# A change to a kernel

A Trainium2 kernel in raw Bass. Each change is traced through the code before it is run; then its result is given, and at the end why.

## The inputs

From the reference program:

~~~python
D_MODEL = 2048
BATCH = 1
SEQ = 256
DEPTH = 2
DIFF_HEADS = 8
DIFF_QK_DIM = 64
DIFF_V_DIM = 128
DIFF_WIDTH = DIFF_HEADS * DIFF_V_DIM
MLA_HEADS = 8
MLA_Q_RANK = 512
MLA_KV_RANK = 512
MLA_NOPE_DIM = 128
MLA_ROPE_DIM = 64
MLA_V_DIM = 128
MLA_WIDTH = MLA_HEADS * MLA_V_DIM
MIX_WIDTH = DIFF_WIDTH + MLA_WIDTH
IN_SIZES = (
    DIFF_HEADS * 2 * DIFF_QK_DIM,
    DIFF_HEADS * 2 * DIFF_QK_DIM,
    DIFF_WIDTH,
    DIFF_WIDTH,
    MLA_Q_RANK,
    MLA_KV_RANK,
    MLA_ROPE_DIM,
    MLA_WIDTH,
)
IN_WIDTH = sum(IN_SIZES)
ROPE_THETA = 10000.0
NUM_BUCKETS = 32
MAX_DISTANCE = 128
BLOCK_Q = 128
EPS = 1e-6
NEG_INF = -1e30
DEPTH_2 = 1
SSM_HEAD_DIM = 64
SSM_HEADS = D_MODEL // SSM_HEAD_DIM
D_SSM = SSM_HEADS * SSM_HEAD_DIM
SSM_GROUPS = 8
HEADS_PER_GROUP = SSM_HEADS // SSM_GROUPS
D_STATE = 128
CONV_WIDTH = 4
SSD_CHUNK = 128
D_XBC = D_SSM + 2 * SSM_GROUPS * D_STATE
ATT_HEAD_DIM = 128
ATT_HEADS = D_MODEL // ATT_HEAD_DIM
D_ATT = ATT_HEADS * ATT_HEAD_DIM
def setup_inputs(seed=0):
    out = dict(first_inputs(seed))
    for name, value in second_inputs(seed + 1).items():
        if name != "x":
            out[name + "_2"] = value
    return out
def setup_inputs(seed=0):
    import zlib
    import numpy as np
    out = dict(_drawn_inputs(seed))
    spreads = {}
    factors = {'diff_subln_g': 5.012, 'mla_q_norm_g': 8.0, 'mla_kv_norm_g': 8.0, 'conv_b_2': 5.491}
    for name, (base, spread) in spreads.items():
        noise = np.random.default_rng([zlib.crc32(name.encode()), seed]).standard_normal(out[name].shape)
        drawn = base * np.exp(spread * noise) if base else spread * noise
        out[name] = __import__('jax').numpy.asarray(drawn.astype(out[name].dtype))
    for name, factor in factors.items():
        out[name] = (out[name] * factor).astype(out[name].dtype)
    return out
~~~

## The kernel

This version passes the check below. Parts that the changes do not touch are left out, as marked.

~~~python
import math
from contextlib import ExitStack, contextmanager
import concourse.bass as bass
from concourse import mybir
F32 = mybir.dt.float32
F32R = mybir.dt.float32r
ALU = mybir.AluOpType
ACT = mybir.ActivationFunctionType
ET = mybir.EngineType
AX = mybir.AxisListType
P = 128
D = 2048
S = 256
T = S // P
DEPTH = 2
UNIT = 512
KC = 2
CHUNK = KC * UNIT
RING = 4
KT = D // P
UC = KT // KC
# ... lines 22 to 24 left out
DH, DQK, DV = 8, 64, 128
MH, NOPE, ROPE, MV = 8, 128, 64, 128
QR = KVR = 512
W_IN = 6208
SH, SG, HPG, SN = 32, 8, 4, 128
HD = 64
# ... lines 31 to 40 left out
B_PRE, B_MLP, B_SSM, B_CW, B_CB, B_DTB, B_AL, B_DS = 0, 16, 32, 48, 176, 208, 240, 272
B_N = 304
class Mark:
    def __init__(self, sem, n, frames):
        self.sem, self.n, self.frames = sem, n, frames
class Marks:
    def __init__(self, nc, plan):
        self.nc, self.plan, self.stack = nc, plan, []
        self.count, self.named = {}, {}
        self.eng = {"pe": nc.tensor, "act": nc.scalar, "dve": nc.vector, "pool": nc.gpsimd,
                    "sp": nc.sync}
        self.handle = {}
    def add(self, name, handle, start=0):
        self.handle[name], self.count[name] = handle, start
    def stride(self, frame, sem):
        return self.plan.get((frame, sem), 0)
    @contextmanager
    def loop(self, name, n, carry=()):
        for eng, names in carry:
            for m in names:
                if m in self.named:
                    self.wait(eng, self.named[m])
        start = dict(self.count)
        with self.nc.Fori(0, n, engines=(ET.PE, ET.Activation, ET.DVE, ET.Pool)) as i:
            frame = {"name": name, "var": i, "n": n, "live": True, "marks": {}}
            self.stack.append(frame)
            yield i
            self.stack.pop()
            frame["live"] = False
        for s in self.count:
            self.plan[(name, s)] = self.count[s] - start[s]
            self.count[s] = start[s] + n * (self.count[s] - start[s])
        for k, m in frame["marks"].items():
            self.plan[(name, "last", k)] = (m.sem, m.n)
    def done(self, ins, sem, name=None, by=1):
        ins.then_inc(self.handle[sem], by)
        self.count[sem] += by
        return self.keep(name, Mark(sem, self.count[sem], list(self.stack)))
    def keep(self, name, m):
        if name:
            self.named[name] = m
            for f in self.stack:
                f["marks"][name] = m
        return m
    def value(self, sem, n, frames, back=None):
        v = n
        for f in frames:
            st = self.stride(f["name"], sem)
            if f["live"]:
                k = f["var"]
                v = v + (k * st if st else 0)
                if f is back:
                    assert not self.plan.get("real") or n - st > 0, (sem, n, st)
# ... lines 94 to 97 left out
    def wait_value(self, eng, sem, v, alone=True):
        self.eng[eng].wait_ge(self.handle[sem], v)
        if alone and not isinstance(v, int):
            self.eng[eng].sem_inc(self.handle["holder_" + eng])
    def wait(self, eng, m):
        if m is not None:
            self.wait_value(eng, m.sem, self.value(m.sem, m.n, m.frames))
    def wait_last(self, eng, name):
# ... lines 106 to 110 left out
        last = self.plan.get((f["name"], "last", name))
        if last is None:
            return self.wait(eng, self.named.get(name))
        sem, n = last
        self.wait_value(eng, sem, self.value(sem, n, list(self.stack), back=f))
def build(nc, plan, x, layer_c, w_in, w_uq, w_ukv, w_out, rel_table, block_c, rows_c, w_in_2,
          w_out_2, w_up, w_down, c_ident, c_tri, c_mask, c_bucket, c_rope, out):
    with ExitStack() as ctx:
        def sb(name, shape, dt=F32):
            return ctx.enter_context(nc.sbuf_tensor(name, shape, dt))
        def sem(name):
            return ctx.enter_context(nc.semaphore(name))
        M = Marks(nc, plan)
        pe, act, dve, pool, sp = nc.tensor, nc.scalar, nc.vector, nc.gpsimd, nc.sync
        wait, done, last, keep = M.wait, M.done, M.wait_last, M.keep
        raw = sb("raw", [P, RING, CHUNK])
        w_hi = sb("w_hi", [P, RING, CHUNK], F32R)
        w_lo = sb("w_lo", [P, RING, CHUNK], F32R)
        a_hi = sb("a_hi", [P, KT, S], F32R)
        a_lo = sb("a_lo", [P, KT, S], F32R)
        b_hi = sb("b_hi", [P, 2 * GT, S], F32R)
        b_lo = sb("b_lo", [P, 2 * GT, S], F32R)
        xres = sb("xres", [P, T, D])
        ident = sb("ident", [P, P])
# ... lines 135 to 139 left out
        bc = sb("bc", [P, B_N])
        ARENA = 21 * 1024
        arena = sb("arena", [P, ARENA])
        stat = sb("stat", [P, 128])
        def cut(at, *shape):
            n = 1
            for v in shape:
                n *= v
            assert at + n <= ARENA, (at, n)
            ap = arena[:, at:at + n]
            if len(shape) == 2:
                return ap.rearrange("p (a b) -> p a b", b=shape[1])
            if len(shape) == 3:
                return ap.rearrange("p (a b c) -> p a b c", b=shape[1], c=shape[2])
            return ap
        pg = ctx.enter_context(nc.psum_tensor("pg", [P, 2, 2, 512], F32))
        pa = ctx.enter_context(nc.psum_tensor("pa", [P, 4, 512], F32))
        bias_dram = nc.dram_tensor("bias_scratch", (P, DH, 512), F32, kind="Internal").ap()
        for e in ("pe", "act", "dve", "pool"):
            M.add(e, sem(f"progress_{e}"), CREDIT)
            M.eng[e].sem_inc(M.handle[e], CREDIT)
        for e in ("pe", "act", "dve", "pool", "sp"):
            M.handle["holder_" + e] = sem(f"holder_{e}")
        landed = [sem(f"landed{s}") for s in range(RING)]
        M.add("rounded", sem("rounded"))
        M.add("split", sem("split"), RING)
        dve.sem_inc(M.handle["split"], RING)
        M.add("used", sem("used"))
        M.count["unit"] = 0
        M.add("out_a", sem("out_a"), 2)
        M.add("out_v", sem("out_v"), 2)
        act.sem_inc(M.handle["out_a"], 2)
# ... lines 172 to 177 stand in the diff
        def stream():
            c = [0]
            def load(src, n, k, base):
                s = c[0] % RING
                num = base + c[0]
                M.wait_value("sp", "split", num + 1)
                dst = raw[:, s, 0:k * n].rearrange("p (k n) -> p k n", k=k)
                sp.dma_start(dst, src.rearrange("(k p) n -> p k n", p=P)).then_inc(landed[s], 32)
# ... lines 186 to 194 left out
            with sp.Fori(0, DEPTH) as l:
# ... lines 196 to 205 left out
                def low_rank(w, c0, cn, h0, hn):
                    for j in range(2):
                        s = c[0] % RING
                        M.wait_value("sp", "split", lb + c[0] + 1)
                        for k in range(KC):
                            dst = raw[:, s, k * UNIT:(k + 1) * UNIT].rearrange("p (h c) -> p h c", h=hn)
                            r0 = (j * KC + k) * P
                            sp.dma_start(dst, w[r0:r0 + P, h0:h0 + hn, c0:c0 + cn]).then_inc(
# ... lines 214 to 255 left out
            for j in range(RING):
                s = (c[0] + j) % RING
                M.wait_value("sp", "split", c[0] + j + 1)
                sp.dma_start(raw[:, s, :].rearrange("p (k n) -> p k n", k=KC),
                             w_down[0:KC * P, 0:UNIT].rearrange("(k p) n -> p k n", p=P)).then_inc(
# ... lines 261 to 264 left out
        def split_next():
            s = M.count["rounded"] % RING
            M.count[f"landed{s}"] += 32
            M.wait_value("act", f"landed{s}", here(f"landed{s}"), alone=False)
            if chunk_no[0]:
                M.wait_value("act", "used", here("used"), alone=False)
            done(act.copy(w_hi[:, s, :], raw[:, s, :]), "rounded")
            M.wait_value("dve", "rounded", here("rounded"), alone=False)
# ... lines 273 to 275 left out
        def host(steps):
            hosted["at"], hosted["steps"] = 0, steps
            for f in steps.get(-1, ()):
                f()
        def multiply(emit):
            s = M.count["used"] % RING
            M.wait_value("pe", "split", here("used") + RING + 1, alone=False)
# ... lines 283 to 288 left out
        def column_chunk(s, k0, par, first, final, a0):
            ins = None
            for kk in range(KC):
                for f in range(4):
                    wh = w_hi[:, s, kk * UNIT + f * P:kk * UNIT + (f + 1) * P]
                    wl = w_lo[:, s, kk * UNIT + f * P:kk * UNIT + (f + 1) * P]
                    o = pg[:, par, f // 2, (f % 2) * S:(f % 2 + 1) * S]
                    ah, al = a_hi[:, a0 + k0 + kk, :], a_lo[:, a0 + k0 + kk, :]
                    for n, (l, r) in enumerate(((wh, ah), (wh, al), (wl, ah))):
                        ins = pe.matmul(o, l, r, start=(first and kk == 0 and f % 2 == 0 and n == 0),
# ... lines 299 to 304 stand in the diff
                wh, wl = w_hi[:, s, kk * n:(kk + 1) * n], w_lo[:, s, kk * n:(kk + 1) * n]
                for t in range(T):
                    ah = (act_hi or a_hi)[:, a0 + k0 + kk, t * P:(t + 1) * P]
                    al = (act_lo or a_lo)[:, a0 + k0 + kk, t * P:(t + 1) * P]
                    for m, (l, r) in enumerate(((ah, wh), (ah, wl), (al, wh))):
                        ins = pe.matmul(pg[:, par, t, 0:n], l, r,
                                        start=(first and kk == 0 and m == 0),
                                        stop=(final and kk == kc - 1 and m == 2))
            return ins
        def unit(kind, evac, chunks=UC, a0=0, n=UNIT, kc=KC, hi=None, lo=None, after=None):
            par = M.count["unit"] % 2
            M.wait_value("pe", "out_a", here("unit") + 1)
            M.wait_value("pe", "out_v", here("unit") + 1)
            for j in range(chunks):
# ... lines 319 to 324 stand in the diff
                multiply(emit)
            M.count["unit"] += 1
            complete = Mark("used", M.count["used"], list(M.stack))
            wait("act", complete)
            wait("dve", complete)
            a, v = evac(par)
            done(v, "out_v")
            done(a or after(), "out_a")
# ... lines 333 to 341 left out
        def fence(engines=("pe", "act", "dve", "pool"), on=("pe", "act", "dve", "pool"), gemm=True):
            for e in engines:
                for o in on + (("used", "out_a", "out_v") if gemm else ()):
                    M.wait_value(e, o, here(o))
        def rstd(ss, dst, width):
            n = ss.shape[1]
            m = done(dve.tensor_scalar(ss, ss, 1.0 / width, EPS, ALU.mult, ALU.add), "dve")
            wait("pool", m)
            return done(pool.tensor_tensor(dst, ss, cvals[:, 1:2].to_broadcast([P, n]), ALU.pow), "pool")
        def transposer(src, a0, gain=None, diag=None, banks=(0, 1, 2, 3), free=None):
            def turn(kp):
                b = banks[kp % len(banks)]
                last("pe", f"bank{b}")
                for kk in range(2):
                    for t in range(T):
                        k = 2 * kp + kk
                        o = pa[:, b, kk * S + t * P:kk * S + (t + 1) * P]
                        if diag is None:
                            ins = pe.transpose(o, src(t)[:, k * P:(k + 1) * P], ident[:, :])
                        else:
                            ins = pe.matmul(o, src(t)[:, k * P:(k + 1) * P], diag(t), start=True,
                                            stop=True)
                m = done(ins, "pe")
                wait("act", m)
                wait("dve", m)
                if free:
                    free(kp)
                if gain is None:
                    dst_h = a_hi[:, a0 + 2 * kp:a0 + 2 * kp + 2, :]
                    dst_l = a_lo[:, a0 + 2 * kp:a0 + 2 * kp + 2, :]
                    ps = pa[:, b, :].rearrange("p (k s) -> p k s", k=2)
                    h = done(act.copy(dst_h, ps), "act")
                    wait("dve", h)
                    return done(dve.tensor_tensor(dst_l, ps, dst_h.bitcast(F32), ALU.subtract), "dve",
                                f"bank{b}")
                for kk in range(2):
                    k = 2 * kp + kk
                    h = done(act.activation(a_hi[:, a0 + k, :], pa[:, b, kk * S:(kk + 1) * S], ACT.Copy,
                                            scale=gain[:, k:k + 1]), "act")
                wait("dve", h)
                for kk in range(2):
                    k = 2 * kp + kk
                    m = done(dve.scalar_tensor_tensor(a_lo[:, a0 + k, :], pa[:, b, kk * S:(kk + 1) * S],
                                                      gain[:, k:k + 1], a_hi[:, a0 + k, :].bitcast(F32),
                                                      ALU.mult, ALU.subtract), "dve", f"bank{b}")
                return m
            return turn
        def feed(turn, n, ahead=3):
            marks = {}
            def bring(kp):
                marks[kp] = turn(kp)
            steps = {k: [] for k in range(-1, n)}
            for kp in range(n):
                steps[max(kp - ahead, -1)].append(lambda kp=kp: bring(kp))
            for kp in range(n):
                steps[kp - 1].append(lambda kp=kp: wait("pe", marks[kp]))
            return steps
        def square_sums(srcs, tmps, ss):
            for i, (src, tmp) in enumerate(zip(srcs, tmps)):
                if i % 2 == 0:
                    a = done(act.activation(tmp, src, ACT.Square, accum_out=ss[:, i:i + 1]), "act")
                else:
# ... lines 404 to 423 stand in the diff
                last("pool", "scored")
                last("pool", "maxed")
                box["staged"] = stage()
            def score_step():
# ... lines 428 to 441 left out
                for mm in range(maps):
                    for i, (a, b, _) in enumerate(ROWS):
                        k = 2 * mm + i
                        m = done(act.activation(sc[e][:, mm, a:b], sc[e][:, mm, a:b], ACT.Exp,
                                                bias=neg[:, k:k + 1], accum_out=den[:, k:k + 1]), "act")
# ... lines 447 to 449 left out
            def turn_step():
                wait("pe", box["weighed"])
                last("pe", "pt_copied")
                for b in range(3):
                    ins = pe.transpose(pa[:, 2, b * P:(b + 1) * P], box["tile"][:, b * P:(b + 1) * P],
                                       ident[:, :])
                m = done(ins, "pe", f"turned{e}")
                wait("act", m)
                last("act", "applied")
                box["pt"] = done(act.copy(pt, pa[:, 2, 0:3 * P]), "act", "pt_copied")
# ... lines 460 to 466 stand in the diff
                m = done(pe.matmul(o[:, 1, :], pt[:, 2 * P:3 * P], v(1), start=False, stop=True), "pe",
                         "applied")
                if turned is not None:
                    last("dve", "out_turned")
# ... lines 471 to 483 stand in the diff
            steps = {-1: [heads[0][0]]}
            for i, (h, when) in enumerate(zip(heads, at)):
                for rank, slot in enumerate(when, 1):
                    fs = steps.setdefault(slot, [])
# ... lines 488 to 495 left out
        bias = cut(19456, DH, S)
        vec = cut(1024, DH, 512)
        diags = cut(18176, 4, P)
        rope = sb("rope", [P, T, 2, ROPE])
        vecs = bias_dram.rearrange("p h j -> (p h j)")
        skew = bass.AP(tensor=vecs.tensor, offset=vecs.offset + P - 1,
                       ap=[[DH * 512 - 1, P], [512, DH], [1, S]])
        for dst, src in ((bucket[0:33, :], c_bucket), (table[0:32, :], rel_table)):
            act.dma_start(dst, src).then_inc(M.handle["ld_table"], 16)
        M.count["ld_table"] = 2 * 16
        sp.dma_start(ident[:, :], c_ident).then_inc(M.handle["ld_x"], 16)
        for t in range(T):
            sp.dma_start(xres[:, t, :], x[t * P:(t + 1) * P, :]).then_inc(M.handle["ld_x"], 16)
        M.count["ld_x"] = 3 * 16
        for dst, src in ((tri[:, :], c_tri), (masks[:, :, :], c_mask), (bc[:, :], block_c),
                         (rope[:, :, :, :], c_rope)):
            act.dma_start(dst, src).then_inc(M.handle["ld_const"], 16)
# ... lines 513 to 516 left out
        M.wait_value("pe", "ld_table", M.count["ld_table"])
        wait("pe", m_tab)
        vmarks = {}
        for h in range(DH):
            if h >= 4:
                wait("pe", vmarks[h - 4])
            m = done(pe.matmul(pa[:, h % 4, :], table[0:33, h:h + 1].to_broadcast([33, P]),
                               bucket[0:33, :], start=True, stop=True), "pe")
# ... lines 525 to 536 stand in the diff
        for e in ("act", "dve"):
            wait(e, m)
        tok = cut(0, T, 8 * UNIT)
        qkT = cut(8 * 1024, 16, S)
# ... lines 541 to 546 stand in the diff
        q_s, k_s, b_st = (cut(16640 + S * i, S) for i in range(3))
        sc = [cut(17408, 2, 3 * P), cut(14 * 1024, 2, 3 * P)]
        w_s = cut(18176, 3 * P)
        pt_s = cut(18560, 3 * P)
# ... lines 551 to 562 stand in the diff
            for e in ("act", "dve"):
                M.wait_value(e, "ld_layer", here("ld_layer"))
            for i in range(2):
                m = done(dve.tensor_tensor_reduce(lamt[:, i, :], lc[:, C_LAM + 128 * i:C_LAM + 128 * i + 64],
                                                  lc[:, C_LAM + 128 * i + 64:C_LAM + 128 * i + 128], 1.0,
# ... lines 568 to 577 left out
            for i in range(4):
                unit("col", copy_cols(lambda half: qkT[:, 4 * i + 2 * half:4 * i + 2 * half + 2, :]))
            host({})
            for e in ("act", "dve", "pool"):
                M.wait_value(e, "ld_bias", M.count["ld_bias"])
                M.wait_value(e, "ld_const", M.count["ld_const"])
# ... lines 584 to 592 stand in the diff
            fence(("dve",))
            for t in range(T):
                za = tok[:, t, 1024:2048].rearrange("p (h v) -> p h v", h=DH)
                g = lc[:, C_SUB:C_SUB + DV].unsqueeze(1).to_broadcast([P, DH, DV])
                m = done(dve.scalar_tensor_tensor(za, za, lc[:, C_INIT + 1:C_INIT + 2], g,
                                                  ALU.mult, ALU.mult), "dve")
            wait("dve", m)
            def diff_head(h, e):
# ... lines 601 to 604 left out
                def score():
                    for mm in range(2):
                        r = slice(mm * DQK, (mm + 1) * DQK)
                        pe.matmul(pa[:, mm, 0:P], q_s[r, 0:P], k_s[r, 0:P], start=True, stop=True)
                        ins = pe.matmul(pa[:, mm, P:3 * P], q_s[r, P:S], k_s[r, 0:S], start=True,
# ... lines 610 to 625 left out
                def finish(_, o, rec, m, rm):
                    ss, rs = stat[:, 80:82], stat[:, 82:84]
# ... lines 628 to 635 left out
                    for t in range(T):
                        m = done(dve.scalar_tensor_tensor(og[:, t, :], o[:, t, :], rs[:, t:t + 1],
                                                          tok[:, t, bass.ds(h * DV + 1024, DV)],
                                                          ALU.mult, ALU.mult), "dve")
                    return m
# ... lines 641 to 647 stand in the diff
                for e in range(2):
                    unit("row", copy_rows(lambda t: tok[:, t, bass.ds(u * (2 * UNIT) + (2048 + e * UNIT),
                                                                      UNIT)]))
            host({})
            fence()
            norm_diag([tok[:, t, 2048 + UNIT * i:2048 + UNIT * (i + 1)] for i in range(2) for t in range(T)],
                      [tmp[:, t, UNIT * i:UNIT * (i + 1)] for i in range(2) for t in range(T)], QR)
# ... lines 655 to 661 stand in the diff
            host(steps)
            unit("row", copy_rows(lambda t: tok[:, t, 2048:2048 + UNIT]), chunks=2, a0=0)
            host({})
            fence(("dve",), on=())
# ... lines 666 to 688 left out
            def turn_roped():
# ... lines 690 to 696 left out
                for t in range(T):
                    ins = pe.transpose(pa[:, 2, t * P:(t + 1) * P], krd[:, t, :], ident[:, :])
# ... lines 699 to 704 left out
            host({3: [lambda: [wait("pe", m) for m in latent_kv]], 7: [turn_roped]})
            for i in range(4):
                unit("col", copy_cols(lambda half: qkT[:, 4 * i + 2 * half:4 * i + 2 * half + 2, :]),
                     chunks=2, a0=4 * (i // 2))
# ... lines 709 to 715 left out
            def latent_head(hp, e):
# ... lines 717 to 721 left out
                def score():
                    k_h = flat(qkT[:, bass.ds(hp * 4 + (MH + e), 1), :])
                    for (a, b, _), qc, nk in zip(ROWS, (slice(0, P), slice(P, S)), (P, S)):
                        pe.matmul(pa[:, 0, a:b], q_s[:, qc], k_h[:, 0:nk], start=True, stop=False)
                        ins = pe.matmul(pa[:, 0, a:b], b_st[r, qc], krT[r, 0:nk], start=False, stop=True)
# ... lines 727 to 746 left out
            fence(("pe",), gemm=False)
            with M.loop("out_diff", 2) as u:
                host(schedule([latent_head(u, e) for e in range(4)],
                              [(0, 2, 3, 4), (1, 3, 4, 5), (3, 5, 6, 7), (4, 6, 7, 7)]))
                for e in range(2):
# ... lines 752 to 781 stand in the diff
            unit("col", copy_cols(lambda half: qkT2[:, 4 * e + 2 * half:4 * e + 2 * half + 2, :]))
        host({})
        with M.loop("qk2", 3) as u:
            for e in range(2):
                unit("col", copy_cols(lambda half: qkT2[:, bass.ds(u * 8 + (8 + 4 * e + 2 * half), 2), :]))
# ... lines 787 to 808 left out
        with M.loop("z", 2) as u:
            host(schedule([dilated_head(u, e) for e in range(8)],
                          [(k, min(k + 2, 15), min(k + 3, 15)) for k in (0, 2, 4, 6, 8, 10, 11, 13)]))
            for e in range(2):
                unit("row", copy_rows(lambda t: z[:, t, bass.ds(u * (2 * UNIT) + e * UNIT, UNIT)]))
        host({})
        fence(("act", "dve", "pool"))
# ... lines 816 to 825 stand in the diff
        dtf = dt.rearrange("p t h -> p (t h)")
        dA = cut(A + 4 * n2, T, SH)
        acs = cut(A + 5 * n2, 3, SH)
        aneg = cut(A + 7 * n2, SH)
        def chain(ins):
# ... lines 831 to 849 left out
        chain(dve.tensor_tensor(v1, v1, s1, ALU.mult))
        chain(dve.tensor_scalar(dtf, dtf, 0.0, None, ALU.max))
        chain(dve.scalar_tensor_tensor(dtf, v1, 2.0, dtf, ALU.mult, ALU.add))
        m = chain(dve.scalar_tensor_tensor(dA, dt, -1.0, aneg.unsqueeze(1).to_broadcast([P, T, SH]),
                                           ALU.mult, ALU.mult))
# ... lines 855 to 860 stand in the diff
                     "pe")
            wait("dve", m)
            done(dve.tensor_copy(acs[:, 0, :], pa[:, 3, 0:SH]), "dve")
            chain(dve.tensor_copy(acs[:, 2, :], pa[:, 3, SH:2 * SH]))
            done(dve.tensor_tensor(acs[:, 1, :], acs[:, 0, :], pa[:, 3, 2 * SH:3 * SH], ALU.subtract),
# ... lines 866 to 886 left out
        def silu_tiles(u, e):
            wait("act", Mark("out_v", M.count["out_v"], list(M.stack)))
# ... lines 889 to 894 left out
        def turn_x(i):
            def step():
# ... lines 897 to 901 left out
                for kk in range(2):
                    for t in range(T):
                        ins = pe.transpose(pa[:, b, (t * 2 + kk) * P:(t * 2 + kk + 1) * P],
                                           xbc[:, 2 * i + kk, t * P:(t + 1) * P], ident[:, :])
                wait("act", done(ins, "pe"))
# ... lines 907 to 909 left out
        steps = {2 + 2 * i: [turn_x(i)] for i in range(8)}
        steps[19] = [dt_sums]
        last_unit = 3 * UC
        def tile_free(kp):
            M.wait_value("act", "used", M.count["used"])
        turn_y = transposer(lambda t: v2t[:, t, :], 0, banks=(2, 3), free=tile_free)
        for kp in range(UC):
            steps.setdefault(last_unit + kp, []).append(lambda kp=kp: turn_y(kp))
# ... lines 918 to 925 stand in the diff
        da_s = cut(G + 640, T, HPG)
        ac_s = cut(G + 656, 3, HPG)
        dec = cut(G + 1024, HPG, 3 * P)
        xdt = cut(G + 2560, T, HPG, HD)
# ... lines 930 to 936 stand in the diff
                last("pool", "scored")
                last("pool", "decayed")
                done(pool.tensor_copy(b_s, flat(xbc[:, bass.ds(g + 16, 1), :])), "pool")
                done(pool.tensor_copy(da_s, dA[:, :, bass.ds(g * HPG, HPG)]), "pool")
                box["staged"] = done(pool.tensor_copy(ac_s, acs[:, :, bass.ds(g * HPG, HPG)]), "pool")
            def score():
# ... lines 943 to 953 left out
                for r in range(HPG):
                    for t in range(T):
                        ins = pe.matmul(pa[:, 1 + r // 2, (r % 2) * S + t * P:(r % 2) * S + (t + 1) * P],
# ... lines 957 to 981 left out
            def apply():
# ... lines 983 to 985 left out
                for r in range(HPG):
# ... lines 987 to 989 left out
                    ins = pe.matmul(o[1], dec[:, r, 2 * P:3 * P], xdt[:, 1, r, :], start=False, stop=True)
# ... lines 991 to 995 left out
                zg = z[:, :, bass.ds(g * (HPG * HD), HPG * HD)]
                m = done(dve.tensor_tensor(yb, yb, zg, ALU.mult), "dve")
                wait("act", m)
                for t in range(T):
                    last("act", "junk")
                    m = done(act.activation(ysq, yb[:, t, :], ACT.Square, accum_out=stat[:, 28 + t:29 + t]),
                             "act", "junk")
                wait("dve", m)
# ... lines 1004 to 1011 stand in the diff
                d = [dst[:, t, bass.ds(u * (2 * UNIT) + e * UNIT, UNIT)] for t in range(T)]
                if not add:
                    return act.copy(d[0], pg[:, par, 0, :]), dve.tensor_copy(d[1], pg[:, par, 1, :])
# ... lines 1015 to 1053 stand in the diff
                             lambda t: diags[:, t, :]), UC))
        h_t = cut(0, 2, 2, UNIT)
        def up(b):
            def evac(par):
                for i in range(2):
# ... lines 1059 to 1084 left out
            for b in range(2):
                up(1 - b)
                down(b, f"down{b}")
        fence(("pe",), gemm=False)
        up(1)
# ... lines 1090 to 1096 stand in the diff
    return M.plan
def _rope_consts(np):
    pos = np.arange(S, dtype=np.float32)
    inv = (1.0 / (10000.0 ** (np.arange(0, ROPE, 2, dtype=np.float32) / ROPE))).astype(np.float32)
# ... lines 1101 to 1123 left out
    return np.stack([causal, dil], axis=1).astype(np.float32)
def kernel(**inputs):
# ... lines 1126 to 1129 left out
    def cols(v):
        return v.reshape(-1, P).T
    def rows(v):
# ... lines 1133 to 1159 left out
    for real in (False, True):
        plan["real"] = real
        nc = bacc.Bacc("TRN2", target_bir_lowering=False, num_devices=1)
        args = {k: nc.dram_tensor(f"in_{k}", v.shape, mybir.dt.from_np(v.dtype),
                                  kind="ExternalInput").ap() for k, v in arrays.items()}
# ... lines 1165 to 1168 left out
~~~

## The check

Each version is built for the chip and then run in the instruction-level simulator with its race detector on. The run must end, and the outputs must be finite and agree with the reference within bounds. A version can fail by a data race, a semaphore race, a deadlock, NaN or inf, wrong values, a read of memory that it has not written, or a refusal by the build. The simulator fills memory that was never written with NaN and refuses most reads of bytes that still belong to an earlier tile.

## Change 1, to the kernel above

~~~diff
--- before.py
+++ after.py
@@ -172,6 +172,7 @@
         dve.sem_inc(M.handle["out_v"], 2)
         for n in ("ld_x", "ld_table", "ld_const", "ld_layer", "ld_bias"):
             M.add(n, sem(n))
+        vec_out = sem("vec_out")
         stored = sem("stored")
         def here(name):
             return M.value(name, M.count[name], M.stack)
@@ -299,6 +300,15 @@
                                         stop=(final and kk == KC - 1 and n == 2),
                                         skip_group_check=True)
             return ins
+        def narrow_chunk(s, k0, par, first, final, n, kc):
+            ins = None
+            for kk in range(kc):
+                wh, wl = w_hi[:, s, kk * n:(kk + 1) * n], w_lo[:, s, kk * n:(kk + 1) * n]
+                ah, al = a_hi[:, k0 + kk, :], a_lo[:, k0 + kk, :]
+                for m, (l, r) in enumerate(((wh, ah), (wh, al), (wl, ah))):
+                    ins = pe.matmul(pg[0:n, par, 0, 0:S], l, r, start=(first and kk == 0 and m == 0),
+                                    stop=(final and kk == kc - 1 and m == 2))
+            return ins
         def row_chunk(s, k0, par, first, final, a0, act_hi=None, act_lo=None, n=UNIT, kc=KC):
             ins = None
             for kk in range(kc):
@@ -319,6 +329,9 @@
                 if kind == "col":
                     def emit(s):
                         return column_chunk(s, j * kc, par, j == 0, j == chunks - 1, a0)
+                elif kind == "narrow":
+                    def emit(s):
+                        return narrow_chunk(s, j * kc, par, j == 0, j == chunks - 1, n, kc)
                 else:
                     def emit(s):
                         return row_chunk(s, j * kc, par, j == 0, j == chunks - 1, a0, hi, lo, n, kc)
@@ -404,20 +417,48 @@
                     v = done(dve.tensor_tensor_reduce(tmp, src, src, 1.0, 0.0, ALU.mult, ALU.add,
                                                       ss[:, i:i + 1]), "dve")
             return a, v
+        parts = stat[:, 0:2 * T * 2].rearrange("p (t i) -> p t i", t=T)
+        def square_part(srcs, tmps, i):
+            M.wait_value("act", "out_v", here("out_v"))
+            for t in range(T):
+                m = done(act.activation(tmps[t], srcs[t], ACT.Square, accum_out=parts[:, t, i:i + 1]), "act",
+                         "parts")
+            return m
+        def sum_parts():
+            last("dve", "parts")
+            two = stat[:, 12:16].rearrange("p (t i) -> p t i", t=T)
+            ss = stat[:, 8:10].rearrange("p (t i) -> p t i", t=T)
+            wait("dve", done(dve.tensor_tensor(two, parts[:, :, 0:2], parts[:, :, 2:4], ALU.add), "dve"))
+            wait("dve", done(dve.tensor_tensor(ss, two[:, :, 0:1], two[:, :, 1:2], ALU.add), "dve"))
+            return stat[:, 8:10]
+        def diag_of(ready, n=T):
+            wait("dve", ready)
+            for i in range(n):
+                m = done(dve.tensor_scalar(diags[:, i, :], ident[:, :], stat[:, 40 + i:41 + i], None,
+                                           ALU.mult), "dve")
+            return m
         def norm_diag(srcs, tmps, width):
             n = len(srcs)
-            ss, rs = stat[:, 32:32 + n], stat[:, 40:40 + n]
-            for m in square_sums(srcs, tmps, ss):
-                wait("dve", m)
-            wait("dve", rstd(ss, rs, width))
-            for i in range(n):
-                m = done(dve.tensor_scalar(diags[:, i, :], ident[:, :], rs[:, i:i + 1], None, ALU.mult),
-                         "dve")
-            wait("pe", m)
+            for m in square_sums(srcs, tmps, stat[:, 32:32 + n]):
+                wait("dve", m)
+            wait("pe", diag_of(rstd(stat[:, 32:32 + n], stat[:, 40:40 + n], width), n))
+        def scaled_halves(ops, tmps):
+            done(dve.memset(parts, 0.0), "dve", "parts")
+            for t in range(T):
+                for i in range(1 + t):
+                    n = D // (1 + t)
+                    cols = slice(i * n, (i + 1) * n)
+                    m = done(ops(t, cols), "dve")
+                    last("act", "parts")
+                    wait("act", m)
+                    done(act.activation(tmps[t][:, cols], xres[:, t, cols], ACT.Square,
+                                        accum_out=parts[:, t, i:i + 1]), "act", "parts")
+            wait("pe", diag_of(rstd(sum_parts(), stat[:, 40:42], D)))
         ROWS = ((0, P, P), (P, 3 * P, 0))
         def head(e, stage, score, maps, mask, scale, weights, pt, v, finish, turned=None, dest=None):
             base = 64 + 32 * e
             n = 2 * maps
+            ot = pa[:, 1, 0:S] if maps == 1 else pa[:, 3, S:2 * S]
             mx, neg, den, rec = (stat[:, base + n * i:base + n * (i + 1)] for i in range(4))
             box = {}
             def stage_step():
@@ -460,7 +501,8 @@
             def apply_step():
                 wait("pe", box["pt"])
                 last("pe", "finished")
-                last("pe", "moved")
+                if maps == 2:
+                    last("pe", "moved")
                 o = pa[:, 3, 0:2 * P].rearrange("p (t v) -> p t v", t=2)
                 pe.matmul(o[:, 0, :], pt[:, 0:P], v(0), start=True, stop=True)
                 pe.matmul(o[:, 1, :], pt[:, P:2 * P], v(0), start=True, stop=False)
@@ -471,13 +513,14 @@
                 box["finished"] = keep("finished", finish(e, o, rec, m, box["rec"]))
             def move_step():
                 wait("pe", box["finished"])
+                last("pe", "moved")
                 for t in range(T):
-                    ins = pe.transpose(pa[:, 3, S + t * P:S + (t + 1) * P], turned[:, t, :], ident[:, :])
+                    ins = pe.transpose(ot[:, t * P:(t + 1) * P], turned[:, t, :], ident[:, :])
                 m = done(ins, "pe", "out_turned")
                 wait("act", m)
-                m = done(act.copy(dest[0], pa[:, 3, S:2 * S]), "act")
-                wait("dve", m)
-                done(dve.tensor_tensor(dest[1], pa[:, 3, S:2 * S], dest[0].bitcast(F32), ALU.subtract),
+                m = done(act.copy(dest[0], ot), "act")
+                wait("dve", m)
+                done(dve.tensor_tensor(dest[1], ot, dest[0].bitcast(F32), ALU.subtract),
                      "dve", "moved")
             return stage_step, score_step, turn_step, apply_step, move_step
         def schedule(heads, at):
@@ -525,12 +568,6 @@
             e, fn = (("act", act.copy), ("dve", dve.tensor_copy))[h % 2]
             wait(e, m)
             vmarks[h] = done(fn(vec[:, h, :], pa[:, h % 4, :]), e)
-        for h in (DH - 2, DH - 1):
-            wait("sp", vmarks[h])
-        sp.dma_start(bias_dram, vec[:, :, :]).then_inc(M.handle["ld_bias"], 16)
-        M.wait_value("sp", "ld_bias", 16)
-        sp.dma_start(bias[:, :, :], skew).then_inc(M.handle["ld_bias"], 16)
-        M.count["ld_bias"] = 32
         stream()
         for e in ("pe", "act", "dve"):
             M.wait_value(e, "ld_x", M.count["ld_x"])
@@ -541,6 +578,7 @@
         qrT = cut(12 * 1024, 4, S)
         krT = cut(13 * 1024, S)
         kr = cut(13 * 1024 + 256, T, ROPE)
+        kr_f = cut(13 * 1024 + 768, S)
         krd = cut(13 * 1024 + 512, T, 2 * ROPE)
         tmp = cut(8 * 1024, T, D)
         rt = cut(14 * 1024, T, 1152)
@@ -551,12 +589,19 @@
         og = cut(18944, T, P)
         junk = cut(19200, P)
         lamt = cut(19200, 2, 64)
-        def next_layer(l):
+        gain_f = cut(14 * 1024, D)
+        def load_layer(l):
             M.wait_value("pool", "dve", here("dve"))
             pool.dma_start(lc[:, :], layer_c[bass.ds(l * P, P), :]).then_inc(M.handle["ld_layer"], 16)
             M.count["ld_layer"] += 16
-            norm_diag([xres[:, t, :] for t in range(T)], [tmp[:, t, :] for t in range(T)], D)
-        next_layer(0)
+        load_layer(0)
+        norm_diag([xres[:, t, :] for t in range(T)], [tmp[:, t, :] for t in range(T)], D)
+        for h in (DH - 2, DH - 1):
+            wait("act", vmarks[h])
+        act.dma_start(bias_dram, vec[:, :, :]).then_inc(vec_out, 16)
+        pool.wait_ge(vec_out, 16)
+        pool.dma_start(bias[:, :, :], skew).then_inc(M.handle["ld_bias"], 16)
+        M.count["ld_bias"] = 16
         for _ in range(RING):
             split_next()
         with M.loop("layer", DEPTH) as l:
@@ -584,9 +629,9 @@
             with M.loop("v_za", 2) as u:
                 for e in range(2):
                     unit("row", copy_rows(lambda t: tok[:, t, bass.ds(u * (2 * UNIT) + e * UNIT, UNIT)]))
-            unit("row", lambda par: (act.copy(kr[:, 0, :], pg[:, par, 0, 0:ROPE]),
-                                     dve.tensor_copy(kr[:, 1, :], pg[:, par, 1, 0:ROPE])),
+            unit("narrow", lambda par: (act.nop(), dve.tensor_copy(kr_f[0:ROPE, :], pg[0:ROPE, par, 0, 0:S])),
                  chunks=2, n=ROPE, kc=KT // 2)
+            kr_there = Mark("out_v", M.count["out_v"], list(M.stack))
             fence(("act", "pool"), on=())
             for t in range(T):
                 m = done(act.activation(tok[:, t, 1024:2048], tok[:, t, 1024:2048], ACT.Silu), "act")
@@ -641,7 +686,10 @@
                 return head(0, stage, score, 2, b_st, DQK ** -0.5, weights, pt_s,
                             lambda t: tok[:, t, bass.ds(h * DV, DV)], finish, og,
                             (flat(b_hi[:, bass.ds(h, 1), :]), flat(b_lo[:, bass.ds(h, 1), :])))
-            fence(("pe",), gemm=False)
+            for b in range(4):
+                last("pe", f"bank{b}")
+            for e in ("out_a", "out_v"):
+                M.wait_value("pe", e, here(e))
             with M.loop("c_zb", 2) as u:
                 host(schedule([diff_head(u * 4 + e, e) for e in range(4)],
                               [(0, 3, 4, 6), (4, 7, 8, 10), (7, 10, 11, 13), (11, 14, 15, 15)]))
@@ -655,7 +703,15 @@
             turn_c = [transposer(lambda t, i=i: tok[:, t, 2048 + UNIT * i:2048 + UNIT * (i + 1)], 4 * i,
                                  lc[:, gc:gc + 4], lambda t, i=i: diags[:, 2 * i + t, :],
                                  banks=(2 * i, 2 * i + 1)) for i, gc in ((0, C_QG), (1, C_KVG))]
+            def turn_kr():
+                wait("pe", kr_there)
+                for t in range(T):
+                    ins = pe.transpose(pa[:, 3, t * ROPE:(t + 1) * ROPE], kr_f[0:ROPE, t * P:(t + 1) * P],
+                                       ident[0:ROPE, 0:ROPE])
+                wait("act", done(ins, "pe"))
+                done(act.copy(kr, pa[:, 3, 0:T * ROPE].rearrange("p (t c) -> p t c", t=T)), "act", "bank3")
             steps = feed(turn_c[0], 2)
+            steps[0].insert(0, turn_kr)
             latent_kv = []
             steps[0].append(lambda: latent_kv.append(turn_c[1](0)))
             steps[1].append(lambda: latent_kv.append(turn_c[1](1)))
@@ -752,30 +808,36 @@
                     unit("row", add_x(u, e), chunks=UC // 2, hi=b_hi, lo=b_lo)
             host({})
             fence(("pe",), gemm=False)
-            with M.loop("out_latent", 2) as u:
+            fence(("pool",), gemm=False)
+            pool.dma_start(gain_f, rows_c[0:P, :]).then_inc(M.handle["ld_layer"], 16)
+            M.count["ld_layer"] += 16
+            for u in range(2):
                 for e in range(2):
                     unit("row", add_x(u, e), chunks=UC // 2, a0=8)
+                    i = 2 * u + e
+                    if i < 3:
+                        square_part([xres[:, t, i * UNIT:(i + 1) * UNIT] for t in range(T)],
+                                    [tmp[:, t, i * UNIT:(i + 1) * UNIT] for t in range(T)], i)
             fence()
-            next_layer(l + 1)
+            load_layer(l + 1)
+            square_part([xres[:, t, 3 * UNIT:] for t in range(T)], [tmp[:, t, 3 * UNIT:] for t in range(T)], 3)
+            wait("pe", diag_of(rstd(sum_parts(), stat[:, 40:42], D)))
         rows = cut(18 * 1024, D)
         def load_row(i):
             M.wait_value("pool", "dve", here("dve"))
             pool.dma_start(rows, rows_c[i * P:(i + 1) * P, :]).then_inc(M.handle["ld_layer"], 16)
             M.count["ld_layer"] += 16
-        load_row(0)
         tmp2 = cut(8 * 1024, T, D)
         xt, st = [xres[:, t, :] for t in range(T)], [tmp2[:, t, :] for t in range(T)]
         M.wait_value("dve", "ld_layer", here("ld_layer"))
-        for t in range(T):
-            m = done(dve.scalar_tensor_tensor(xres[:, t, :], xres[:, t, :], stat[:, 40 + t:41 + t], rows,
-                                              ALU.mult, ALU.mult), "dve")
-            if t == 0:
-                wait("act", m)
-        wait("dve", m)
         z = cut(0, T, D)
         qkT2 = cut(4 * 1024, 32, S)
         v2t = cut(12 * 1024, T, D)
-        norm_diag(xt, st, D)
+        done(dve.tensor_copy(stat[:, 42:44], stat[:, 40:42]), "dve")
+        wait("dve", Mark("dve", M.count["dve"], []))
+        scaled_halves(lambda t, c: dve.scalar_tensor_tensor(xres[:, t, c], xres[:, t, c],
+                                                            stat[:, 42 + t:43 + t], gain_f[:, c],
+                                                            ALU.mult, ALU.mult), st)
         host(feed(transposer(lambda t: xres[:, t, :], 0, bc[:, B_PRE:B_PRE + KT],
                              lambda t: diags[:, t, :]), UC))
         for e in range(2):
@@ -816,10 +878,17 @@
         for t in range(T):
             done(act.activation(z[:, t, :], z[:, t, :], ACT.Silu), "act")
         dt = cut(16 * 1024, T, SH)
-        unit("row", lambda par: (act.copy(dt[:, 0, :], pg[:, par, 0, 0:SH]),
-                                 dve.tensor_copy(dt[:, 1, :], pg[:, par, 1, 0:SH])),
+        dt_f = cut(16896, S)
+        unit("narrow", lambda par: (act.nop(), dve.tensor_copy(dt_f[0:SH, :], pg[0:SH, par, 0, 0:S])),
              chunks=1, n=SH, kc=KT)
-        fence(("act", "dve"), on=())
+        fence(("pe",), on=())
+        for t in range(T):
+            ins = pe.transpose(pa[:, 3, t * SH:(t + 1) * SH], dt_f[0:SH, t * P:(t + 1) * P],
+                               ident[0:SH, 0:SH])
+        m = done(ins, "pe")
+        wait("dve", m)
+        m = done(dve.tensor_copy(dt, pa[:, 3, 0:T * SH].rearrange("p (t c) -> p t c", t=T)), "dve", "bank3")
+        wait("dve", m)
         A = 16 * 1024 + 64
         n2 = T * SH
         v1, v2, s1, s2 = (cut(A + n2 * i, n2) for i in range(4))
@@ -855,6 +924,7 @@
         summed_dt = m
         def dt_sums():
             wait("pe", summed_dt)
+            last("pe", "bank3")
             pe.matmul(pa[:, 3, 0:SH], tri[:, :], dA[:, 0, :], start=True, stop=True)
             pe.matmul(pa[:, 3, SH:2 * SH], tri[:, :], dA[:, 1, :], start=True, stop=True)
             m = done(pe.matmul(pa[:, 3, 2 * SH:3 * SH], ones[:, :], dA[:, 0, :], start=True, stop=True),
@@ -918,8 +988,13 @@
         host(steps)
         for u in (2, 3):
             for e in range(2):
+                if (u, e) == (3, 1):
+                    fence(("pool",), on=("pe", "act", "dve"))
                 unit("col", conv(u, e), after=lambda: silu_tiles(u, e))
         host({})
+        for b in range(4):
+            last("pe", f"bank{b}")
+        last("pool", "bank3")
         G = 12 * 1024
         b_s = cut(G, S)
         c_m = cut(G + 256, 3 * P)
@@ -930,7 +1005,7 @@
         yb = cut(G + 3072, T, HPG * HD)
         ysq = cut(G + 3584, HPG * HD)
         mix = cut(4 * 1024, T, D)
-        def scan_group(g):
+        def scan_group(g, e):
             x_g = xs[:, :, bass.ds(g * (HPG * HD), HPG * HD)].rearrange("p t (r c) -> p t r c", r=HPG)
             box = {}
             def stage():
@@ -1004,8 +1079,9 @@
                 m = rstd(stat[:, 28:30], stat[:, 30:32], HPG * HD)
                 wait("dve", m)
                 for t in range(T):
-                    done(dve.tensor_scalar(zg[:, t, :], yb[:, t, :], stat[:, 30 + t:31 + t], None,
-                                           ALU.mult), "dve", "gated")
+                    m = done(dve.tensor_scalar(zg[:, t, :], yb[:, t, :], stat[:, 30 + t:31 + t], None,
+                                               ALU.mult), "dve", "gated")
+                keep(f"gated{e}", m)
             return stage, score, apply
         def put(dst, u, e, add):
             def evac(par):
@@ -1015,39 +1091,38 @@
                 done(dve.tensor_tensor(d[0], d[0], pg[:, par, 0, :], ALU.add), "dve")
                 return act.nop(), dve.tensor_tensor(d[1], d[1], pg[:, par, 1, :], ALU.add)
             return evac
-        fence()
         with M.loop("out_att", 2) as u:
-            g4 = [scan_group(u * 4 + e) for e in range(4)]
+            g4 = [scan_group(u * 4 + e, e) for e in range(4)]
             host({-1: [g4[0][0]], 0: [g4[0][1], g4[1][0]], 4: [g4[0][2], g4[1][1], g4[2][0]],
                   8: [g4[1][2], g4[2][1], g4[3][0]], 11: [g4[2][2]], 12: [g4[3][1]], 15: [g4[3][2]]})
             for e in range(2):
                 unit("row", put(mix, u, e, False))
         host({})
-        fence()
+        fence(("pool",))
         load_row(1)
-        host(feed(transposer(lambda t: z[:, t, :], 0, bc[:, B_SSM:B_SSM + KT]), UC))
-        for u in range(2):
-            for e in range(2):
-                unit("row", put(mix, u, e, True))
+        turn_z = transposer(lambda t: z[:, t, :], 0, bc[:, B_SSM:B_SSM + KT], banks=(0, 1, 2))
+        last("pe", "decayed")
+        def turn_group(kp):
+            last("pe", f"gated{max(kp - 4, 0)}")
+            return turn_z(kp)
+        host(feed(turn_group, UC))
+        tmp3 = cut(12 * 1024, T, D)
+        def gained(i):
+            c = slice(i * UNIT, (i + 1) * UNIT)
+            square_part([mix[:, t, c] for t in range(T)], [tmp3[:, t, c] for t in range(T)], i)
+            wait("dve", Mark("out_v", M.count["out_v"], []))
+            for t in range(T):
+                done(dve.tensor_tensor(tmp2[:, t, c], mix[:, t, c], rows[:, c], ALU.mult), "dve")
+        M.wait_value("dve", "ld_layer", here("ld_layer"))
+        for i in range(D // UNIT):
+            unit("row", put(mix, i // 2, i % 2, True))
+            gained(i)
         host({})
-        fence()
-        def add_normed(src, i):
-            M.wait_value("dve", "ld_layer", here("ld_layer"))
-            for t in range(T):
-                done(dve.tensor_tensor(tmp2[:, t, :], src[:, t, :], rows, ALU.mult), "dve")
-                m = done(act.activation(tmp3[:, t, :], src[:, t, :], ACT.Square,
-                                        accum_out=stat[:, t:t + 1]), "act")
-            wait("dve", m)
-            wait("dve", rstd(stat[:, 0:2], stat[:, 2:4], D))
-            ms = [done(dve.scalar_tensor_tensor(xres[:, t, :], tmp2[:, t, :], stat[:, 2 + t:3 + t],
-                                                xres[:, t, :], ALU.mult, ALU.add), "dve")
-                  for t in range(T)]
-            return ms
-        tmp3 = cut(12 * 1024, T, D)
-        ms = add_normed(mix, 1)
-        wait("act", ms[0])
-        wait("dve", ms[1])
-        norm_diag(xt, st, D)
+        m = rstd(sum_parts(), stat[:, 42:44], D)
+        wait("dve", m)
+        scaled_halves(lambda t, c: dve.scalar_tensor_tensor(xres[:, t, c], tmp2[:, t, c],
+                                                            stat[:, 42 + t:43 + t], xres[:, t, c],
+                                                            ALU.mult, ALU.add), st)
         done(dve.memset(mix, 0.0), "dve")
         load_row(2)
         host(feed(transposer(lambda t: xres[:, t, :], 0, bc[:, B_MLP:B_MLP + KT],
@@ -1090,7 +1165,16 @@
         down(0, "down_last0")
         down(1, "down_last1")
         fence()
-        for t, m in enumerate(add_normed(mix, 2)):
+        M.wait_value("dve", "ld_layer", here("ld_layer"))
+        for t in range(T):
+            done(dve.tensor_tensor(tmp2[:, t, :], mix[:, t, :], rows, ALU.mult), "dve")
+            m = done(act.activation(tmp3[:, t, :], mix[:, t, :], ACT.Square, accum_out=stat[:, t:t + 1]),
+                     "act")
+        wait("dve", m)
+        wait("dve", rstd(stat[:, 0:2], stat[:, 2:4], D))
+        for t in range(T):
+            m = done(dve.scalar_tensor_tensor(xres[:, t, :], tmp2[:, t, :], stat[:, 2 + t:3 + t],
+                                              xres[:, t, :], ALU.mult, ALU.add), "dve")
             wait("act", m)
             act.dma_start(out[t * P:(t + 1) * P, :], xres[:, t, :]).then_inc(stored, 16)
         act.wait_ge(stored, T * 16)
~~~

### Trace

1. Hunks in order.
 - `vec_out` semaphore added.
 - `narrow_chunk`: weights stationary, output `pg[0:n, par, 0, 0:S]`; `unit` gains kind "narrow".
 - `parts` = stat 0:8, with `square_part`, `sum_parts` (12:16, 8:10), `diag_of` (40+) and `scaled_halves`.
 - `head`: `ot` is bank 1 for one map, bank 3 upper half for two; the "moved" waits shift.
 - Bias DMAs leave SP for act and pool, and `ld_bias` ends at 16.
 - `kr_f`, `gain_f`, `load_layer`.
 - `kr` goes through the narrow unit, then `turn_kr` in bank 3.
 - The PE fence before `c_zb` becomes bank, out_a and out_v waits.
 - `out_latent` is unrolled, with partial squares and the `gain_f` load.
 - Final input scaling uses `gain_f` and halves.
 - `dt` goes through `dt_f` and bank 3.
 - Pool fence before conv unit (3,1); bank waits replace `fence()` before the scan.
 - `gated{e}` marks, `turn_group`, `gained(i)`, and the tail inlined.

2. Narrow unit. For `kr`, n=64, kc=8, chunks=2: a slot holds 8·64=512 columns of 1024, and k0+kk runs 0..15. lhsT [128,64] and rhs [128,256] give [64,256], 256 fp32 in one bank. Start is set at k=0, m=0 only and stop at the last. For `dt`, n=32, kc=16, also 512 columns. The product order (hi·hi, weight-hi·act-lo, weight-lo·act-hi) keeps the three terms. Legal and equal in value.

3. `kr_f` = 13·1024+768..14·1024. `krd` ends at 13·1024+768 and `rt`, `sc[1]` and `gain_f` start at 14·1024, so it touches neither side. `turn_kr` waits `kr_there` (out_v, frame layer) and transposes [64,128] into `pa[:,3,t*64..]`. Bank 3 was last used by the diff heads, before a full `fence()`. The copy is marked "bank3", and `turn_c[1](1)`, on bank 3, does `last("pe","bank3")`. Does dve see `kr`? `fence(("dve",), on=())` waits out_a; the same unit's real `act.copy` increments it after the hosted copy, and the Trainium skill, in its PSUM page, calls the ScalarE queue strict FIFO. That orders it.

4. Bias. Act waits vmarks 6 and 7, stores `vec`, and `vec_out` becomes 16; pool waits 16 and reads `skew`, so the DRAM read follows the full increment. act, dve and pool wait `ld_bias` 16 before `tok` overwrites `vec` (1024..5120). The last address, 127·4095+127+7·512+255, is inside the scratch.

5. `head`. Latent slots (0,2,3,4),(1,3,4,5): at slot 4 move 0 writes bank 1, apply 1 writes bank 3. Does apply still need "moved"? With one map nothing reads bank 3 after "finished", and apply waits that. Successive moves wait "moved". Latent scoring uses `pa[:,0]` only. In two-map heads bank 3 is shared, and apply keeps `last("pe","moved")`.

6. PE waits before `c_zb`. The v part of `tok` is covered by out_a and out_v; banks 0..3 by the dve marks, each after its act copy. Staged q and k come through the heads' own waits. Closed.

7. `gain_f`, 14·1024..16·1024, overlaps `sc[1]` and `rt`. The pool fence waits pe, act, dve and pool first. `ld_layer`: 16 before the loop, 32 per layer. The layer top waits 16 then 48; after the loop 80. Each value needs every DMA issued so far, so no partial sum is met. Layer 1 reloads `gain_f` after its own use of the area.

8. `square_part` in the unrolled units: i=0,1,2, then 3 after `fence()`. Act waits out_v, and writes `tmp` 8..12K over `qkT`, whose PE and pool reads precede PE's fence and hence "used". Lines of `add_x` are left out. `sum_parts` adds columns 0:2 to 2:4, then the pair: four chunks summed.

9. `scaled_halves`: memset of `parts`, row tile 0 whole, row tile 1 in two halves; unused columns stay 0. Act waits both the memset mark and each dve op. rstd writes 40:42 while the scale sits in 42:44. In the second use `tmp2` is both operand and square scratch, but act writes a half only after dve has read it. Diags 0 and 1 occupy 18176..18432 and `rows` starts at 18432: adjacent, not overlapping. `v2t` covers `gain_f` only after act has waited the last dve read.

10. `dt_f` = 16896..17152, the place of the old `k_s`; the fence after the z loop has dve wait for its readers. PE waits out_v before transposing; bank 3's dve readers precede that out_v in dve order. dve then waits PE and copies `dt`. However A=16448 and n2=64, so `aneg` = 16896..16928 overlaps `dt_f`. If act writes `aneg` without first waiting on a dve result, it meets dve's `dt_f` write or PE's read, since act's fence is gone. Lines 831 to 849, which write `aneg`, are left out. Any dve write comes after `wait("dve", m)`, and an act write placed behind the chained dve steps is ordered too. Open risk, not a printed fault.

11. Scan entry. Slots 24..31 host `turn_y`, which reads `v2t` 12..16K in unit (3,1), after the pool fence. Then pool stages `b_s` at 12K. Does it overtake PE? `last("pool","bank3")` waits the dve mark of kp=7 (bank 3), after every transpose. B tiles 16..23 come from u=2, evacuated before the pool fence. C tiles 24..27 come from (3,0), covered by PE's out_a wait in the first `out_att` unit; tiles 28..31 are needed only in the second trip. `a_hi` and `a_lo` are covered by the PE bank waits.

12. After `out_att`: `z` columns of kp are group kp. kp 0..3 wait `gated0` of the last trip, later than all of trip 0; kp 4..7 wait `gated0..3`. `turn_z` uses banks 0..2, guarded by "decayed" and by the last apply. Pool's full fence precedes `rows` over the former contents. Act overwrites `a_hi` only after waiting on a PE transpose issued after the gemm reads.

13. `gained(i)`: the add's second op carries out_v, and both act and dve wait it. `tmp3` overlays scan scratch whose readers precede it through used and out_v. The act-written `mix[:,0]` is before dve's add: the transposer made dve wait a later act mark. `memset(mix)` follows `sum_parts`, which waited for the squares. The tail equals the old `add_normed`.

14. Weighing: no certain fault in printed lines. The riskiest new access is pool's staging into 12K over `v2t`, closed by `last("pool","bank3")`; what stays open is `aneg` over `dt_f`. The forecast is a pass, with a data race as the main alternative.

Verdict before the run: it passes the check (chance of passing: 69 in 100).

### Result

The version passed the check.

## Why change 1 passed

A near version failed with a semaphore race:

~~~text
SemaphoreRace: Activation (I-3746) increments semaphore 116:out_a from 10 to 11 and is not ordered after PE (I-3888)'s wait for it >= 10, which can be met by Activation (I-3638) (incremented it to 10) and also by this update: on hardware the wait may pass after either.
~~~

From that version to this one:

~~~diff
--- before.py
+++ after.py
@@ -689,4 +689,6 @@
             for b in range(4):
                 last("pe", f"bank{b}")
+            for e in ("out_a", "out_v"):
+                M.wait_value("pe", e, here(e))
             with M.loop("c_zb", 2) as u:
                 host(schedule([diff_head(u * 4 + e, e) for e in range(4)],
~~~

The risky place is PE's entry to `c_zb`. `unit` waits `M.wait_value("pe", "out_a", here("unit") + 1)`. `out_a` starts at 2 and rises once per unit. By the printed units of layer 0 (four for `qkT`, four in `v_za`, one for `kr`), units 7 and 8 raise it to 10 and 11, and the first `c_zb` unit, number 9, waits for 10. These numbers match the message: I-3638 makes 10, I-3746 makes 11, and PE's I-3888 waits for 10. The message names only instructions, but the waits added at this place are the whole difference to the version that passed.

The near version had only the four `last("pe", f"bank{b}")` waits, which do not put unit 8's increment before PE. The added `M.wait_value("pe", e, here(e))` waits for 11, so that increment is ordered before the later wait for 10. Before the change, `fence(("pe",), gemm=False)` waited for ACT's progress, including the Silu work queued after that increment.

The deciding rule is this: a wait must not be one that a further increment, ordered neither with the wait nor after the increments that the wait counted, can also meet. The message does not say why ordinary back-to-back units are not reported. Both increments are ACT's, but unit 8's is attached to `act.nop()`. The Trainium skill, in its PSUM page, calls a nop a sequencer instruction whose increment can fire while earlier engine work is in flight, so the strict FIFO queue alone does not show that a value of 10 implies unit 7's copy has finished. A value of 11 does, because it needs every increment so far. Whether the near version would do harm on a chip was not run.

The trace in hindsight. The forecast was right. Step 6 reached the deciding lines, but closed them only for data: "The v part of `tok` is covered by out_a and out_v". It did not ask whether the next unit's wait for 10 could be met by the increment to 11, so the real risk was half closed. Recounted: `ld_layer` 16, 48, 80; `aneg` 16896..16928. Step 10 left act's possible write of `aneg` over `dt_f` open on left-out lines, and step 8 noted that the lines of `add_x` are left out. The pass shows no race reported there in the simulator; it settles nothing about the chip.

To carry over. When a full fence before a loop is narrowed to selected waits, check also the counting semaphores that the loop's first wait uses: an increment beyond the awaited value that can also meet that wait in place of a counted one must still be ordered with that wait or after the increments that the wait counted, even where the data is already safe.
